# A change to a kernel

A Trainium2 kernel in raw Bass. Each change is traced through the code before it is run; then its result is given, and at the end why.

## The inputs

From the reference program:

~~~python
D_MODEL = 2048
BATCH = 1
SEQ = 256
DEPTH = 1
SGU_WIDTH = D_MODEL // 2
SGU_CHUNK = 128
SGU_GROUPS = 8
SGU_GROUP_DIM = SGU_WIDTH // SGU_GROUPS
HY_WIDTH = D_MODEL // 2
HY_ORDER = 2
HY_SHORT = 3
HY_EMB = 33
HY_BANDS = (HY_EMB - 1) // 2
HY_FILTER_HIDDEN = 64
HY_DIRS = 2
HY_DECAY_TARGET = 1e-2
HY_FAST_DECAY = 0.3
HY_SLOW_DECAY = 1.5
HY_FILTER_INIT_SCALE = 0.05
N_BRANCHES = 2
D_FF = 4 * D_MODEL
IN_WIDTH = 2 * SGU_WIDTH + (HY_ORDER + 1) * HY_WIDTH + N_BRANCHES * D_MODEL
N_MOD = 6
DEEPNORM_ALPHA = (2.0 * DEPTH) ** 0.25
DEEPNORM_BETA = (8.0 * DEPTH) ** -0.25
LN_EPS = 1e-5
DEPTH_2 = 2
PLE_DIM = 256
POOL_EXPAND = 2
E_POOL = POOL_EXPAND * D_MODEL
POOL_WINDOWS = (2, 4, 8, 16)
N_POOL_GROUPS = len(POOL_WINDOWS)
G_POOL = E_POOL // N_POOL_GROUPS
N_HEADS = D_MODEL // 128
Q_RANK = 512
KV_RANK = 512
NOPE_DIM = 128
ROPE_DIM = 64
V_DIM = 128
QK_DIM = NOPE_DIM + ROPE_DIM
E_MLA = N_HEADS * V_DIM
ROPE_THETA = 10000.0
Q_BLOCK = 128
NEG_INF = -1e30
def setup_inputs(seed=0):
    out = dict(first_inputs(seed))
    for name, value in second_inputs(seed + 1).items():
        if name != "x":
            out[name + "_2"] = value
    return out
def setup_inputs(seed=0):
    import zlib
    import numpy as np
    out = dict(_drawn_inputs(seed))
    spreads = {}
    factors = {'b_ada': 4.589,
     'b_in': 8.0,
     'sgu_ln_g': 8.0,
     'sgu_ln_b': 8.0,
     'sgu_b': 8.0,
     'hy_conv_b': 8.0,
     'hy_w1': 5.372,
     'hy_b1': 8.0,
     'hy_w2': 4.528,
     'hy_b2': 8.0,
     'hy_freq': 8.0,
     'hy_w3': 4.513,
     'b_o': 4.278,
     'b_m1': 8.0,
     'b_m2': 3.976,
     'post_norm_2': 2.74,
     'pool_scale_2': 3.306,
     'mla_q_norm_2': 5.577,
     'mla_kv_norm_2': 3.804,
     'ple_norm_2': 23.172}
    for name, (base, spread) in spreads.items():
        noise = np.random.default_rng([zlib.crc32(name.encode()), seed]).standard_normal(out[name].shape)
        drawn = base * np.exp(spread * noise) if base else spread * noise
        out[name] = __import__('jax').numpy.asarray(drawn.astype(out[name].dtype))
    for name, factor in factors.items():
        out[name] = (out[name] * factor).astype(out[name].dtype)
    return out
~~~

## The kernel

This version passes the check below. Parts that the changes do not touch are left out, as marked.

~~~python
from contextlib import ExitStack
import math
import numpy as np
import concourse.bass as bass
from concourse import mybir
from concourse.alu_op_type import AluOpType as ALU
F32 = mybir.dt.float32
F32R = mybir.dt.float32r
I32 = mybir.dt.int32
ACT = mybir.ActivationFunctionType
AX = mybir.AxisListType
ds = bass.ds
P = 128
S = 256
D = 2048
KT = D // P
# ... lines 17 to 121 left out
        self.first, self.rounds, self.chunks = first, rounds, chunks
        self.pattern = "".join(f + r for f, r in chunks)
# ... lines 124 to 153 left out
def stages():
# ... lines 155 to 157 left out
    first = 0
    for name, rounds, chunks in STREAM:
# ... lines 160 to 174 left out
def block_kernel(nc, a, out):
    ctx = ExitStack()
    ST = stages()
    def sem(name):
        return ctx.enter_context(nc.semaphore(name))
# ... lines 180 to 185 left out
    res = at("res", 64, [2, D])
    x_hi = at("x_hi", 80, [KT, S], F32R)
    xT = at("xT", 80, [KT, S])
    x_lo = at("x_lo", 96, [KT, S], F32R)
# ... lines 190 to 277 left out
    y_fm = [at(f"y_fm{i}", 190 + 4 * i, [4, S]) for i in range(2)]
    bias_bc = [at(f"bias_bc{i}", kb, [CH]) for i, kb in enumerate((198, 200, 168, 170))]
    ident = at("ident", 202, [P])
# ... lines 281 to 283 left out
    mod = at("mod", 203.5, [6, KT])
# ... lines 285 to 310 left out
    ps = ctx.enter_context(nc.psum_tensor("ps", [P, 8, CH], F32))
    fm_ps = [ps[:, 4 + 2 * g:6 + 2 * g, :].rearrange("p a (b s) -> p (a b) s", s=S) for g in range(2)]
# ... lines 313 to 323 left out
    mod_ready = sem("mod_ready")
    pair_empty = sem("pair_empty")
    fm_full = sem("fm_full")
    fm_empty = sem("fm_empty")
# ... lines 328 to 359 left out
    s_step = sem("s_step")
# ... lines 361 to 385 left out
    gate_stored = [sem(f"gate_stored{i}") for i in range(2)]
    gate_loaded = [sem(f"gate_loaded{i}") for i in range(2)]
    mix_ready = sem("mix_ready")
    mix_turned = sem("mix_turned")
    x_again = sem("x_again")
    normed_ready = sem("normed_ready")
    bias_o_in = sem("bias_o_in")
    ln_in = [sem(f"ln_in{i}") for i in range(2)]
# ... lines 394 to 399 stand in the diff
    tile_full = sem("tile_full")
    tile_scaled = sem("tile_scaled")
    tile_hi = sem("tile_hi")
    tile_lo = sem("tile_lo")
    g2_ready = sem("g2_ready")
    ff_ready = sem("ff_ready")
    ln2_in = sem("ln2_in")
    res_ready = sem("res_ready")
# ... lines 408 to 415 left out
    direct_hi = sem("direct_hi")
# ... lines 417 to 448 left out
    DIRECT = dict(mixed=0, ln1=4, ln2=12, pooled=20, scaled=28, p=36, h=(37, 51), h2=41, q=45, kv=46, o=47)
# ... lines 450 to 453 left out
    def chunk_end(st, i, c):
        pattern = "".join(f + r for f, r in st.chunks[:c + 1])
# ... lines 456 to 497 left out
    def _(sync):
        def load(st, i, j, src):
            slot = st.slot(j)
            kind = st.pattern[j]
# ... lines 502 to 593 left out
        st = ST["in_vu"]
        for j, kind in enumerate(st.pattern):
# ... lines 596 to 612 left out
        st = ST["mix"]
        w = b = 0
        for j, kind in enumerate(st.pattern):
# ... lines 616 to 622 left out
        st = ST["w_o"]
        w = 0
        for j, kind in enumerate(st.pattern):
# ... lines 626 to 656 left out
        def chunks(st, w, col):
# ... lines 658 to 662 left out
        st = ST["pool_g"]
# ... lines 664 to 682 left out
        st = ST["mla_in"]
# ... lines 684 to 710 left out
    def _(pool):
        steps = [0]
        def then(ins):
            steps[0] += 1
            ins.then_inc(g_step, 1)
            pool.wait_ge(g_step, steps[0])
# ... lines 717 to 740 left out
        pool.wait_ge(fm_full, 2)
        load_spec(0)
        pool.wait_ge(mod_ready, 1)
# ... lines 744 to 746 left out
        pool.wait_ge(fm_full, 3)
# ... lines 748 to 750 left out
        for i in range(4):
            if i >= 2:
                pool.wait_ge(mix_ready, i - 1)
            if i < 2:
                pool.wait_ge(fm_full, 4)
# ... lines 756 to 769 left out
        pool.dma_start(res[:], a["x"][0].rearrange("(t p) n -> p t n", p=P)).then_inc(x_again, 16)
        pool.wait_ge(normed_ready, 2)
# ... lines 772 to 775 left out
        pool.wait_ge(fm_empty, 12)
        load_ln(0)
        pool.wait_ge(fm_full, 28)
# ... lines 779 to 782 left out
        pool.wait_ge(half_used, end(ST["m2"]))
        pool.dma_start(ln2_g[:], a["ln2_g"][0].partition_broadcast(P)).then_inc(ln2_in, 16)
        pool.dma_start(ln2_b[:], a["ln2_b"][0].partition_broadcast(P)).then_inc(ln2_in, 16)
        pool.wait_ge(normed_ready, 5)
        pool.dma_start(pool_r[:], a["k_pool"].partition_broadcast(P)).then_inc(pool_in, 16)
        pool.wait_ge(fm_full, 47)
# ... lines 789 to 794 left out
        for b in (0, 2):
            nc.gpsimd.affine_select(out=mask[:, b], in_=mask[:, b], compare_op=ALU.is_ge, fill=NEG, base=0,
                                    pattern=[[-1, P]], channel_multiplier=1).then_inc(mask_ready, 1)
# ... lines 798 to 800 left out
    def _(pe):
        mm = nc.tensor.matmul
        def products(st, i, j, half, kt, hi, lo, banks, first, last, tiles=(0, 1)):
            slot = st.half_slot(j, half)
            pe.wait_ge(lo_split, st.half(i, j) + half + 1)
            for c in range(2):
                wh, wl = (w[slot][:, c * CH:(c + 1) * CH] for w in (w_hi, w_lo))
                k = kt + c if isinstance(kt, int) else kt[0]
                start, stop = (first and c == 0, last and c == 1) if isinstance(kt, int) else (first, last)
                for t in tiles:
                    bank = banks(c, t)
                    xh, xl = (x(k)[:, t * P:(t + 1) * P] if callable(x) else x[:, k, t * P:(t + 1) * P]
                              for x in (hi, lo))
                    mm(bank, xh, wl, start=start, stop=False)
                    mm(bank, xh, wh, start=False, stop=False)
                    ins = mm(bank, xl, wh, start=False, stop=stop)
            if 1 in tiles:
                ins.then_inc(half_used, 1)
            elif last and half == 1:
                ins.then_inc(first_done, 1)
        def idle_turns(bank, n):
            for _ in range(n):
                nc.tensor.transpose(ps[:, bank, 0:P], ident[:], ident[:])
        def pair(m):
            return lambda c, t: ps[:, 2 * m + t, :]
        def chunk(st, i, c, m, m_static, hi, lo, kts=KT, middle=None, early=None):
# ... lines 827 to 840 left out
        def units(st, i, m, hi, lo, which, tiles=(0, 1), c=0, ready=None):
            base = sum(len(f + r) for f, r in st.chunks[:c])
            loads = [base + j for j, kind in enumerate("".join(st.chunks[c])) if kind == "w"]
# ... lines 844 to 850 left out
        def split_units(st, i, m, hi, lo, which, c=0, ready=None):
            units(st, i, m, hi, lo, which[:-2], c=c, ready=ready)
            for t in range(2):
                units(st, i, m, hi, lo, which[-2:], (t,), c=c, ready=ready)
        def turned_chunk(st, m, g, turn_q, hi, lo, ahead=False):
            for q in range(2):
                if q or not ahead:
                    turn_q(q)
            pe.wait_ge(pair_empty, m - 1)
            for u in range(4):
                pe.wait_ge(fm_empty, g + u - 3)
# ... lines 862 to 884 stand in the diff
                                          res[:, t, (4 * q + k) * P:(4 * q + k + 1) * P], ident[:])
            return ins
        def turn_tile_0(g):
            pe.wait_ge(fm_empty, g - 5)
            pe.wait_ge(normed_first, 1)
            turn_tile(g, 0, 0).then_inc(tile_full, 1)
        def tiles_apart_chunk(st, m, g, n):
            loads = [j for j, kind in enumerate("".join(st.chunks[0])) if kind == "w"]
            pe.wait_ge(pair_empty, m - 1)
            turn_tile_0(g)
            idle_turns(2 * (m % 2) + 1, 10)
            def tile_0(half):
                pe.wait_ge(tile_lo, half + 1)
                products(st, 0, loads[0], half, 2 * half, x_hi, x_lo, pair(m % 2), half == 0, False, (0,))
            def normed_turn(q):
                pe.wait_ge(normed_ready, n + q + 1)
                turn(g + q, res, q)
            def unit_half(u, half, tiles=(0, 1)):
                if half:
                    pe.wait_ge(fm_empty, g + u - 3)
                else:
                    pe.wait_ge(normed_half, n + u + 1)
                products(st, 0, loads[u], half, 4 * u + 2 * half, x_hi, x_lo, pair(m % 2), u + half == 0,
                         u + half == 4, tiles)
            tile_0(0)
            pe.wait_ge(normed_ready, n + 1)
            turn_tile(g, 0, 1).then_inc(fm_full, 1)
            tile_0(1)
            normed_turn(1)
            unit_half(0, 0, (1,))
            unit_half(0, 1, (1,))
            unit_half(1, 0)
            normed_turn(2)
            unit_half(1, 1)
            normed_turn(3)
            for u in (2, 3):
                unit_half(u, 0)
                unit_half(u, 1)
# ... lines 923 to 955 left out
        def turn(g, src, q, slot=None):
            slot = g % 2 if slot is None else slot
            if not isinstance(g, int) or g >= 6:
                pe.wait_ge(fm_empty, g - 5)
            for k in range(4):
                for t in range(2):
                    ins = nc.tensor.transpose(fm_ps[slot][:, k, t * P:(t + 1) * P],
                                              src[:, t, (4 * q + k) * P:(4 * q + k + 1) * P], ident[:])
            ins.then_inc(fm_full, 1)
        def turn_heads(g, q):
            pe.wait_ge(fm_empty, g - 5)
# ... lines 967 to 970 left out
            ins.then_inc(fm_full, 1)
# ... lines 972 to 1003 left out
        st = ST["first"]
        def group_half(q, c, half, first=None, last=None):
# ... lines 1006 to 1008 left out
        def group_unit(q, c, first=None, last=None):
# ... lines 1010 to 1067 left out
        st = ST["in_vu"]
# ... lines 1069 to 1071 left out
        st = ST["in_h"]
# ... lines 1073 to 1083 left out
        st = ST["in_h2"]
# ... lines 1085 to 1089 left out
        def turn_signal(n):
            b, o = n // 2, n % 2
            if n == 0:
                pe.wait_ge(fm_empty, 2)
# ... lines 1094 to 1102 left out
        def forward(n):
            pe.wait_ge(tm_lo, n + 1)
            if n == 0:
                pe.wait_ge(mod_ready, 1)
# ... lines 1107 to 1126 left out
        def turn_back(n):
# ... lines 1128 to 1132 left out
            ins.then_inc(fm_full if n % 2 else hy_i, 1)
        st = ST["in_g"]
# ... lines 1135 to 1144 left out
        st = ST["mix"]
        pe.wait_ge(fm_empty, 2)
        for i in range(4):
# ... lines 1148 to 1150 left out
            if i == 1:
                pe.wait_ge(ada_added, 16 * 2)
                pe.wait_ge(fm_empty, 4)
# ... lines 1154 to 1157 left out
            if i:
                pe.wait_ge(mod_ready, 2)
                pe.wait_ge(mix_ready, i)
                turn(8 + i - 1, mixed[(i - 1) % 2], 0)
        st = ST["w_o"]
        def mixed_turned(u):
            pe.wait_ge(fm_empty, 5 + u)
        pe.wait_ge(pair_empty, 25)
        units(st, 0, 26, x_hi, x_lo, range(2), ready=mixed_turned)
        pe.wait_ge(mix_ready, 4)
        turn(11, mixed[1], 0)
        units(st, 0, 26, x_hi, x_lo, range(2, 4), ready=mixed_turned)
        for c in (1, 2, 3):
            pe.wait_ge(pair_empty, 26 + c - 1)
# ... lines 1172 to 1189 stand in the diff
                        pe.wait_ge(pair_empty, n + 30)
                        turn(n + 15, ff_stage[1 - c], 0, slot=(1 + c) % 2)
            return body
        rounds(pe, st, m1_round(st, 0))
        rounds(pe, ST["m1b"], m1_round(ST["m1b"], 8))
        st = ST["m2"]
        def m2_chunk(c, which, many=units):
            many(st, c, 46 + c, x_hi, x_lo, which, ready=lambda u: pe.wait_ge(fm_lo, 7 + 16 * c + u))
# ... lines 1198 to 1203 left out
        pe.wait_ge(fm_empty, 28)
# ... lines 1205 to 1211 left out
        st = ST["pool_u"]
# ... lines 1213 to 1226 left out
        def pool_g_round(i):
            pe.wait_ge(fm_empty, i * 2 + 34)
# ... lines 1229 to 1243 left out
        st = ST["pool_out"]
# ... lines 1245 to 1249 left out
        pe.wait_ge(fm_empty, 47)
# ... lines 1251 to 1255 left out
        ins.then_inc(fm_full, 1)
        units(st, 0, 74, pooled_hi, pooled_lo, range(2, 7))
        pe.wait_ge(fm_empty, 48)
# ... lines 1259 to 1262 left out
        pe.wait_ge(fm_empty, 49)
# ... lines 1264 to 1271 left out
        st = ST["mla_in"]
        pe.wait_ge(pair_empty, 85)
        for u in range(4):
            pe.wait_ge(fm_empty, 54 + u)
# ... lines 1276 to 1282 left out
        st = ST["k_pe"]
        pe.wait_ge(pair_empty, 87)
        for half in range(2):
# ... lines 1286 to 1311 left out
        pe.wait_ge(fm_empty, 58)
# ... lines 1313 to 1376 left out
        pe.wait_ge(fm_empty, 59)
# ... lines 1378 to 1385 left out
        st = ST["mla_g"]
# ... lines 1387 to 1401 left out
        st = ST["w_out"]
        pe.wait_ge(pair_empty, 106)
        for u in range(4):
# ... lines 1405 to 1407 left out
            pe.wait_ge(fm_empty, 60 + u)
# ... lines 1409 to 1418 left out
    def _(act):
        steps = [0]
        def then(ins):
            steps[0] += 1
            ins.then_inc(s_step, 1)
            act.wait_ge(s_step, steps[0])
# ... lines 1425 to 1427 left out
        def round_half(st, i, j, half):
# ... lines 1429 to 1434 left out
            nc.scalar.copy(by_ktile(st, w_hi[st.half_slot(j, half)][:, 0:n]), raw_half(st, j, half)).then_inc(hi_split, 1)
# ... lines 1436 to 1445 left out
        def run(st, i, hook, before=None, tail=None):
# ... lines 1447 to 1460 left out
        def no(i, c):
            pass
        def direct(g, hi, scale=None, slot=None):
            act.wait_ge(fm_full, g - 3)
            bank = fm_ps[g % 2 if slot is None else slot]
            if scale is None:
                ins = nc.scalar.copy(hi, bank)
            else:
# ... lines 1469 to 1474 stand in the diff
                act.wait_ge(mod_ready, 4)
            for k in range(2):
                n = 4 * q + k
                ins = nc.scalar.activation(y_fm[q % 2][:, k, s], fm_ps[g % 2][:, k, s], ACT.Identity,
                                           scale=scale[:, n:n + 1], bias=bias[:, n:n + 1])
            then(ins)
            nc.scalar.copy(x_hi[:, 4 * q:4 * q + 2, s], y_fm[q % 2][:, 0:2, s]).then_inc(direct_hi, 1)
            act.wait_ge(y_ready, q + 1 if g < 16 else q + 5)
            nc.scalar.copy(x_hi[:, 4 * q + 2:4 * q + 4, s], y_fm[q % 2][:, 2:4, s]).then_inc(direct_hi, 1)
        def affine(scale, bias, q):
# ... lines 1485 to 1499 left out
        nc.scalar.activation(hid_dif[HID:P, :], hid_arg[HID:P, :], ACT.Sin, scale=-1.0).then_inc(hid_sin, 1)
        def spectrum_out(it, m):
            act.wait_ge(spec_mm, 2 * it + m + 1)
            bank = spec_bank(it, m)
            nc.scalar.copy(spec_out[it][:, 2 * m:2 * m + 2], ps[:, bank:bank + 2, :]).then_inc(spec_copied, 1)
# ... lines 1505 to 1508 left out
        def columns_load():
# ... lines 1510 to 1514 left out
            act.dma_start(ident[:], a["k_ident"]).then_inc(ident_in, 16)
        def group_hi(q, half):
# ... lines 1517 to 1521 left out
            for k in (2 * half, 2 * half + 1):
                n = 4 * q + k
                ins = nc.scalar.activation(y_fm[q % 2][:, k], xT[:, n], ACT.Identity, scale=mod[:, 1, n:n + 1],
                                           bias=mod[:, 0, n:n + 1])
# ... lines 1526 to 1530 left out
        st = ST["first"]
# ... lines 1532 to 1562 left out
        nc.scalar.copy(part_u[:], ps[:, 6:8, :]).then_inc(part_kept, 1)
# ... lines 1564 to 1578 left out
        def round_dft(m):
# ... lines 1580 to 1583 left out
            nc.scalar.copy(dft_hi[:, m:m + 2, :, part], dft[:, m:m + 2, :, part]).then_inc(dft_round, 1)
# ... lines 1585 to 1587 left out
        def conv_center(n):
# ... lines 1589 to 1601 left out
            for ct in range(4):
                ins = nc.scalar.activation(hy[n // 3][:, n % 3, ct], z[:, ct], ACT.Identity,
                                           scale=conv_column("w", n, ct, 1), bias=conv_column("b", n, ct))
# ... lines 1605 to 1616 left out
        st = ST["in_h"]
# ... lines 1618 to 1632 left out
        def inverse_copy(n):
            act.wait_ge(inv_mm, n + 1)
            nc.scalar.copy(y_tm[:], ps[:, 4:6, :]).then_inc(inv_kept, 1)
        def in_g(i, c):
            n = 2 * i + c
            if n == 0:
                act.wait_ge(fm_full, 2)
                for q in range(2):
                    nc.scalar.copy(ya_hi[:, 4 * q:4 * q + 4, :], fm_ps[q]).then_inc(fm_hi, 1)
                conv_center(5)
            else:
                if c:
                    act.wait_ge(hy_f, i + 1)
                    nc.scalar.copy(hy_odd[:], ps[:, 5:8:2, :]).then_inc(odd_copied, 1)
# ... lines 1647 to 1651 left out
        def signal_copy(n):
            act.wait_ge(tm_full, n + 1)
            nc.scalar.copy(hy_hi[:], ps[:, 6:8, :]).then_inc(tm_ready, 1)
        def round_products(n):
            for m in range(2):
# ... lines 1657 to 1660 left out
                nc.scalar.copy(prod_hi[m][:], prod_re[:] if m == 0 else spec[:, 2:4]).then_inc(hy_round, 1)
        def yb_round(b):
            act.wait_ge(hy_gated, 2 * b + 2)
            nc.scalar.copy(hy_r[b][:, 1], hy[b][:, 0]).then_inc(fm_hi, 1)
        st = ST["in_g"]
# ... lines 1666 to 1669 left out
        def mix_hook(_, c):
# ... lines 1671 to 1674 left out
            elif c == 3:
                act.wait_ge(ada_summed, 2)
                act.wait_ge(mod_ready, 1)
                nc.scalar.copy(acc[0][:], ps[:, 4:8, :].rearrange("p a n -> p (a n)")).then_inc(mod_ready, 1)
            elif c % 2 == 0 and c >= 4:
                mixed_operand(c // 2 - 2)
        def mixed_operand(i):
            direct(8 + i, x_hi[:, 4 * i:4 * i + 4])
        run(ST["mix"], 0, mix_hook)
        run(ST["w_o"], 0, lambda i, c: mixed_operand(2) if c == 0 else warm_root() if c == 3 else None,
            tail=lambda i, c: mixed_operand(3) if c == 0 else None)
        def root_of_tile(t, known, done, count):
            act.wait_ge(known, count)
# ... lines 1688 to 1700 stand in the diff
        def relu2(n, c):
            wait_apart(act, fm_full, n + 13)
            if isinstance(n, int) and n == 0:
                act.wait_ge(fm_empty, 12)
            for k in range(4):
                ins = nc.scalar.activation(ff[:, ds(n * 4 + k, 1)], fm_ps[c][:, k:k + 1], ACT.Relu,
                                           bias=fm_a[:, ds(n * 4 + k, 1)])
            ins.then_inc(fm_empty, 1)
            wait_apart(act, fm_empty, n + 13)
            nc.scalar.activation(ff[:, ds(n * 4, 4)], ff[:, ds(n * 4, 4)], ACT.Square).then_inc(ff_ready, 1)
        def ln_operand(g, q, scale, bias):
# ... lines 1712 to 1719 stand in the diff
            if isinstance(i, int) and i == 0:
                run_at(ST["m1a"], 0, {4: m1_start, 6: ln_operand(12, 2, mod[:, 4], mod[:, 5]),
                                      8: ln_operand(12, 3, mod[:, 4], mod[:, 5])})
            else:
                run(ST["m1a"], i, m1_hook(0))
        rounds(act, ST["m1a"], m1a_round)
        rounds(act, ST["m1b"], lambda i: run(ST["m1b"], i, m1_hook(8)))
        def ff_round(c, u):
            if c == 0:
                act.wait_ge(ff_ready, u + 1)
            nc.scalar.copy(x_hi[:, 4 * (u % 4):4 * (u % 4) + 4], ff[:, 4 * u:4 * u + 4]).then_inc(fm_hi, 1)
# ... lines 1731 to 1738 left out
        def gate2_copy():
            act.wait_ge(ada_summed, 4)
            nc.scalar.copy(acc[0][:], ps[:, 4:8, :].rearrange("p a n -> p (a n)")).then_inc(g2_ready, 1)
        run_at(ST["m2"], 0, ff_rounds(0, {2: lambda: relu2(14, 0), 4: lambda: relu2(15, 1), 8: gate2_copy}))
        for c in (1, 2, 3):
            run_at(ST["m2"], c, ff_rounds(c, {8: warm_root} if c == 3 else {}))
        def pool_u_hook(i, c):
            n = i * 2 + c
            if n >= 3:
                pool_round(n - 3)
        def pool_copy(n):
            act.wait_ge(fm_full, 33 + n)
            nc.scalar.copy(pool_src[2 if n == 7 else n % 2][:], fm_ps[n % 2]).then_inc(fm_empty, 1)
        def pool_round(n):
            act.wait_ge(pooled, n + 1)
# ... lines 1754 to 1760 stand in the diff
                h_squares(0, n, 0, squares_out)
        def h_squares(which, c, ready, junk):
            act.wait_ge(res_ready, ready + c + 1)
            for t in range(2):
                nc.scalar.activation(junk[:, t, cols(c)], res[:, t, cols(c)], ACT.Square,
                                     accum_out=h_ss[:, which, t, c:c + 1]).then_inc(h_sq, 1)
        def root_of_sum(k):
            act.wait_ge(rms_sum, k + 1)
            nc.scalar.activation(rms[:, k, 1], rms[:, k, 0], ACT.Sqrt, scale=1.0 / D, bias=eps[:, 0:1]) \
                .then_inc(rms_root, 1)
        run_at(ST["pool_u"], 0, {1: lambda: root_of_tile(0, var_first, std_first, 1), 3: tile_operand, 4: pool_start, 6: ln_operand(32, 2, mod[:, 0], mod[:, 1]),
# ... lines 1772 to 1776 left out
        def pool_sigmoid(i, c):
# ... lines 1778 to 1783 left out
            for t in range(2):
                ins = nc.scalar.activation(pool_gate[:, t], ps[:, 2 + t, :], ACT.Sigmoid,
                                           scale=rms[:, RMS_X2, 2, t:t + 1])
# ... lines 1787 to 1817 left out
        def proj_copy(layer, n):
# ... lines 1819 to 1822 left out
            nc.scalar.copy(proj[layer][:, :, cols(n)], ps[:, 2 * (m % 2):2 * (m % 2) + 2, :]).then_inc(pair_empty, 1)
        def h_operand(layer, q):
            hi = (x2_hi, x_hi)[layer]
# ... lines 1826 to 1828 left out
        def gate_sigmoid(layer, c, tiles=(0, 1)):
# ... lines 1830 to 1838 left out
            for t in tiles:
                ins = nc.scalar.activation(gate_sig_tm[c % 2][:, t], pair_bank(m, t), ACT.Sigmoid,
                                           scale=rms[:, RMS_H[layer], 2, t:t + 1])
# ... lines 1842 to 1931 left out
        def head_exp(h):
# ... lines 1933 to 1935 left out
            for t in range(2):
                blocks = slice(t, 2 * t + 1)
                nc.scalar.activation(prob[h % 2][:, blocks], score[h % 2][:, blocks], ACT.Exp,
                                     bias=sm_max[:, h % 4, t:t + 1], accum_out=sm_sum[:, h % 4, t:t + 1]) \
# ... lines 1940 to 1959 left out
        def mla_sigmoid(c):
# ... lines 1961 to 1964 left out
            for t in range(2):
                ins = nc.scalar.activation(mla_sig[c][:, t], pair_bank(m, t), ACT.Sigmoid,
                                           scale=rms[:, RMS_H2, 2, t:t + 1])
# ... lines 1968 to 1988 left out
    def _(dve):
        steps = [0]
        tt, tsc, stt = nc.vector.tensor_tensor, nc.vector.tensor_scalar, nc.vector.scalar_tensor_tensor
        def then(ins):
            steps[0] += 1
            ins.then_inc(v_step, 1)
            dve.wait_ge(v_step, steps[0])
# ... lines 1996 to 2004 left out
        def run_at(st, i, hooks, ada=None):
# ... lines 2006 to 2018 left out
        def add_ada(st, i, j, block_n, kk):
            dve.wait_ge(raw_full[st.slot(j)], st.landed(i, j))
            done = st.before("a", i, j)
# ... lines 2022 to 2028 left out
        def run(st, i, hook, ada=None, before=None, tail=None):
# ... lines 2030 to 2047 left out
        def direct_rest(g, d, hi, lo, scale=None):
# ... lines 2049 to 2068 left out
        def hidden(layer):
            dve.wait_ge(hid_mm, layer + 1)
            part = slice(0, P if layer else HID)
            bias, freq = hid_cols[part, layer:layer + 1], hid_cols[part, 2:3]
# ... lines 2073 to 2122 left out
        def out_of_pair(done, m, out_):
# ... lines 2124 to 2128 left out
            bias = bias_bc[slot][:].unsqueeze(1).to_broadcast([P, 2, CH])
            bank = 2 * m if m < 4 else 2 * (m % 2)
            if m == 3:
                dve.wait_ge(part_kept, 1)
                then(tt(part_u[:], part_u[:], bias, ALU.add))
                bias = part_u[:]
            tt(out_, ps[:, bank:bank + 2, :], bias, ALU.add).then_inc(pair_empty, 1)
        def vu_out(m):
            done = first_half(3, m, 1) if m < 3 else end(ST["in_vu"])
# ... lines 2138 to 2313 left out
        def signal_rest(n):
            if n == 0:
                dve.wait_ge(conv_done, 6)
                dve.wait_ge(ada_summed, 1)
                nc.vector.tensor_copy(mod[:, 2], ps[:, 4, 0:KT]).then_inc(mod_ready, 1)
            dve.wait_ge(tm_ready, n + 1)
            tt(hy_lo[:], ps[:, 6:8, :], hy_hi[:].bitcast(F32), ALU.subtract).then_inc(tm_lo, 1)
        def products_rest(n):
            for m in range(2):
                dve.wait_ge(hy_round, 2 * n + m + 1)
                src = prod_re[:] if m == 0 else spec[:, 2:4]
                tt(prod_lo[m][:], src, prod_hi[m][:].bitcast(F32), ALU.subtract).then_inc(hy_split, 1)
        def regate(n):
            b, o = n // 2, n % 2
            if o:
                dve.wait_ge(fm_full, 3 + b)
# ... lines 2330 to 2336 left out
            if o:
                ins.then_inc(fm_empty, 1)
                dve.wait_ge(fm_empty, 3 + b)
# ... lines 2340 to 2342 left out
        def yb_rest(b):
            dve.wait_ge(fm_hi, 7 + b)
            tt(hy_r[b][:, 2], hy[b][:, 0], hy_r[b][:, 1].bitcast(F32), ALU.subtract).then_inc(fm_lo, 1)
        def in_g(i, c):
            n = 2 * i + c
            if n == 0:
                for q in range(2):
                    dve.wait_ge(fm_hi, 5 + q)
                    tt(ya_lo[:, 4 * q:4 * q + 4, :], fm_ps[q], ya_hi[:, 4 * q:4 * q + 4, :].bitcast(F32), ALU.subtract) \
                        .then_inc(fm_empty, 1)
# ... lines 2353 to 2359 left out
        st = ST["in_g"]
# ... lines 2361 to 2365 left out
        st = ST["mix"]
        def mix_out(i, branch):
# ... lines 2368 to 2370 left out
            if branch == 0:
                dve.wait_ge(gate_loaded[n], 32 * (i // 2 + 1))
                if i >= 2:
                    dve.wait_ge(fm_full, 3 + i)
                tt(mixed[n][:], banks, gate_in[n][:, 0], ALU.mult).then_inc(pair_empty, 1)
            else:
                tt(mix_b[:], banks, gate_in[n][:, 1], ALU.mult).then_inc(pair_empty, 1)
                dve.wait_ge(pair_empty, 18 + 2 * i + 2)
                tt(mixed[n][:], mixed[n][:], mix_b[:], ALU.add).then_inc(mix_ready, 1)
# ... lines 2380 to 2396 left out
        def branch_add(which, st, c, tiles=(0, 1), between=None):
            part = slice(tiles[0], tiles[-1] + 1)
            wait_chunk(dve, st, c, tiles[-1])
            m = M_LN[which] + c
            gate = acc[0][:, cols(c)]
            ins = tt(tmp[:, part], ps[:, 2 * (m % 2):2 * (m % 2) + 2, :][:, part],
                     gate.unsqueeze(1).to_broadcast([P, len(tiles), CH]), ALU.mult)
            if tiles[-1]:
                ins.then_inc(pair_empty, 1)
                dve.wait_ge(pair_empty, m + 1)
            else:
                then(ins)
            then(tt(res[:, part, cols(c)], res[:, part, cols(c)], tmp[:, part], ALU.add))
            if between:
                between()
            for t in tiles:
                ins = nc.vector.bn_stats(stats[:, t, c, :], res[:, t, cols(c)])
            if c == 3:
                then(ins)
                for t in tiles:
                    ins = nc.vector.bn_aggr(mv[:, t], stats[:, t].rearrange("p a b -> p (a b)"))
                if tiles[-1]:
                    ins.then_inc(var_ready, 1)
                elif which:
                    ins.then_inc(var_first, 1)
        def o_prepare(c):
            if c == 0:
                dve.wait_ge(mod_ready, 2)
# ... lines 2425 to 2442 left out
        def normalize(q):
            for t in range(2):
                part = res[:, t, cols(q)]
                ins = tsc(part, part, mv[:, t, 0:1], rstd[:, 1, t:t + 1], ALU.subtract, ALU.mult)
            ins.then_inc(normed_ready, 1)
        def normalize_tile(q, t):
            part = res[:, t, cols(q)]
            return tsc(part, part, mv[:, t, 0:1], rstd[:, 1, t:t + 1], ALU.subtract, ALU.mult)
        def inverse_of_tile(t, done, count):
            dve.wait_ge(done, count)
            then(nc.vector.reciprocal(rstd[:, 1, t:t + 1], rstd[:, 0, t:t + 1]))
# ... lines 2454 to 2469 stand in the diff
                n = 4 * q + k
                ins = tsc(y_fm[q % 2][:, k, s], fm_ps[g % 2][:, k, s], scale[:, n:n + 1], bias[:, n:n + 1],
                          ALU.mult, ALU.add)
            ins.then_inc(y_ready, 1)
        def affine_rest(q, d, s=slice(0, S)):
            for k, done in ((0, normed_half), (2, fm_empty)):
                dve.wait_ge(direct_hi, d + 2 * q + 1 + k // 2)
                part = slice(4 * q + k, 4 * q + k + 2)
                tt(x_lo[:, part, s], y_fm[q % 2][:, k:k + 2, s], x_hi[:, part, s].bitcast(F32), ALU.subtract) \
                    .then_inc(done, 1)
        def copy_pair(st, i, c, slot, to, free=None):
            dve.wait_ge(half_used, chunk_end(st, i, c))
            if free is not None:
                dve.wait_ge(fm_full, free)
# ... lines 2484 to 2496 left out
        def ln1_first(q):
            affine_first(12 + q, q, mod[:, 4], mod[:, 5])
        def ln1_rest(q):
            affine_rest(q, DIRECT["ln1"])
        def first_norm():
            branch_add(0, ST["w_o"], 3, (1,))
            inv_std(1)
            for q in range(2):
                normalize(q)
            dve.wait_ge(ada_summed, 3)
            dve.wait_ge(mod_ready, 2)
            tsc(mod[:, 3], ps[:, 0, 0:KT], 1.0, None, ALU.add).then_inc(mod_ready, 1)
            dve.wait_ge(mod_ready, 3)
            tt(mod[:, 4], mod[:, 3], fm_b[:, COL["ln1_g"]:COL["ln1_g"] + KT], ALU.mult)
# ... lines 2511 to 2518 stand in the diff
            normalize(2)
        def m1a_round(i):
            ada = lambda i, n: (5, i * 4 + n)
            if isinstance(i, int) and i == 0:
                run_at(ST["m1a"], 0, {0: lambda: branch_add(0, ST["w_o"], 3, (0,)), 2: first_norm, 3: second_norm,
                                      4: lambda: normalize(3), 5: lambda: ln1_first(2), 6: lambda: ln1_rest(2),
                                      7: lambda: ln1_first(3), 8: lambda: ln1_rest(3),
                                      12: lambda: m1_out(ST["m1a"], 0, 0, 0)}, ada)
# ... lines 2527 to 2530 left out
        def ff_rest(c, u):
            dve.wait_ge(fm_hi, 9 + 16 * c + u)
            s = 4 * (u % 4)
            tt(x_lo[:, s:s + 4], ff[:, 4 * u:4 * u + 4], x_hi[:, s:s + 4].bitcast(F32), ALU.subtract).then_inc(fm_lo, 1)
# ... lines 2535 to 2543 left out
        def ff_prepare(c):
# ... lines 2545 to 2547 left out
            gain, shift, bias = (lnp[c % 2][:, n] for n in range(3))
# ... lines 2549 to 2552 left out
            tt(part, part, wide(shift), ALU.add).then_inc(prep_done, 1)
# ... lines 2554 to 2564 left out
        def pool_rest(n):
            dve.wait_ge(direct_hi, DIRECT["pooled"] + n + 1)
            then(tt(pooled_lo[:, 4 * n:4 * n + 4], pool_val[:], pooled_hi[:, 4 * n:4 * n + 4].bitcast(F32), ALU.subtract))
        def pool_levels(n, levels):
            if 0 in levels:
                dve.wait_ge(fm_empty, 33 + n)
# ... lines 2571 to 2577 left out
        def pool_mean(n):
# ... lines 2579 to 2584 left out
            stt(out=pool_val[:, :, w - 1:S], in0=pool_sum[:, :, w - 1:S], scalar=1.0 / w, in1=u[:, :, w - 1:S],
                op0=ALU.mult, op1=ALU.subtract).then_inc(pooled, 1)
# ... lines 2587 to 2596 left out
        def pool_u_out(n):
            dve.wait_ge(half_used, chunk_end(ST["pool_u"], n // 2, n % 2))
            if n >= 2:
                dve.wait_ge(fm_full, 31 + n)
            for t in range(2):
                ins = tsc(u_stage[n % 2][:, t], pair_bank(n, t), rms[:, RMS_X2, 2, t:t + 1], None, ALU.mult)
            ins.then_inc(pair_empty, 1)
        def ln2_first(q):
            affine_first(32 + q, q, mod[:, 0], mod[:, 1])
        def ln2_rest(q):
# ... lines 2607 to 2620 stand in the diff
            normalize(2)
        def x2_out(n):
            if n == 0:
                dve.wait_ge(ln2_in, 32)
            dve.wait_ge(fm_full, 29 + n)
            part = res[:, :, cols(n)]
            then(tt(part, part, wide(ln2_g[:, cols(n)]), ALU.mult))
            tt(part, part, wide(ln2_b[:, cols(n)]), ALU.add).then_inc(res_ready, 1)
# ... lines 2629 to 2651 left out
        def pool_product(i, c):
# ... lines 2653 to 2655 left out
            if not isinstance(n, int) or n >= 2:
                dve.wait_ge(fm_full, n + 39)
# ... lines 2658 to 2663 left out
        def pool_g_hook(i, c):
# ... lines 2665 to 2675 left out
            if c == 1:
                if i == 0:
                    dve.wait_ge(fm_full, 40)
# ... lines 2679 to 2717 left out
        def h_rest(layer, q):
            hi, lo = ((x2_hi, x2_lo), (x_hi, x_lo))[layer]
# ... lines 2720 to 2724 left out
        def gate_add(layer, c, tiles=(0, 1)):
            dve.wait_ge(pair_empty, M_GATE[layer] + c + 1 + (tiles == (1,)))
# ... lines 2727 to 2729 left out
            tt(res[:, part, cols(c)], res[:, part, cols(c)], gated, ALU.add).then_inc(res_ready, 1)
# ... lines 2731 to 2799 left out
        def rotate(x1, x2, cos, sin, scratch, done=None):
# ... lines 2801 to 2897 left out
        def o_rest(q):
            hi, lo = (x_hi[:, 4 * q:4 * q + 4], x_lo[:, 4 * q:4 * q + 4]) if q else (o0_hi[:], o0_lo[:])
# ... lines 2900 to 2926 left out
~~~

## The check

Each version is built for the chip and then run in the instruction-level simulator with its race detector on. The run must end, and the outputs must be finite and agree with the reference within bounds. A version can fail by a data race, a semaphore race, a deadlock, NaN or inf, wrong values, a read of memory that it has not written, or a refusal by the build. The simulator fills memory that was never written with NaN and refuses most reads of bytes that still belong to an earlier tile. The race detector takes semaphore waits and drains, with what follows from them, as order. Queue order serves between TensorE's matmuls and transposes, except in the row-tile case below; on another engine it does not order a compute instruction's write after an earlier compute instruction's read, whatever the distance. It also counts as data races, when nothing orders them, two engines on one PSUM bank and 32-partition quadrant, reads included; two matmuls from different row tiles of one tiling mode into one bank and quadrant; and two Pool instructions in which different Q7 cores both read or both write the same 16 partitions, the cores being counted from each operand's start partition. A wait on an engine's compute instruction covers its earlier compute instructions. Most reads of SBUF or PSUM bytes last written under another tensor's name are refused, padding included.

## Change 1, to the kernel above

~~~diff
--- before.py
+++ after.py
@@ -394,6 +394,9 @@
     prep_done = sem("prep_done")
     y_ready = sem("y_ready")
     normed_half = sem("normed_half")
+    pair_scaled = sem("pair_scaled")
+    pair_hi = sem("pair_hi")
+    pair_lo = sem("pair_lo")
     var_first = sem("var_first")
     std_first = sem("std_first")
     normed_first = sem("normed_first")
@@ -862,23 +865,34 @@
                 units(st, 0, m, hi, lo, (u,))
                 if u < 2:
                     turn_q(u + 2)
-        def normed_chunk(st, m, g, turn_q, first):
-            pattern = "".join(st.chunks[0])
-            loads = [j for j, kind in enumerate(pattern) if kind == "w"]
+        def first_tiles_chunk(st, m, g):
+            loads = [j for j, kind in enumerate("".join(st.chunks[0])) if kind == "w"]
+            def normed_turn(q):
+                pe.wait_ge(normed_ready, q + 1)
+                turn(g + q, res, q)
+            def unit_half(u, half, tiles=(0, 1)):
+                if tiles == (0,):
+                    pe.wait_ge(pair_lo, half + 1)
+                elif half:
+                    pe.wait_ge(fm_empty, g + u - 3)
+                else:
+                    pe.wait_ge(normed_half, u + 1)
+                products(st, 0, loads[u], half, 4 * u + 2 * half, x_hi, x_lo, pair(m % 2), u + half == 0,
+                         u + half == 4, tiles)
             pe.wait_ge(pair_empty, m - 1)
-            for q in range(2):
-                turn_q(q)
-            idle_turns(2 * (m % 2) + 1, 8)
-            for u in range(4):
-                for half in range(2):
-                    if half:
-                        pe.wait_ge(fm_empty, g + u - 3)
-                    else:
-                        pe.wait_ge(normed_half, first + u + 1)
-                    products(st, 0, loads[u], half, 4 * u + 2 * half, x_hi, x_lo, pair(m % 2), u + half == 0,
-                             u + half == 4)
-                if u < 2:
-                    turn_q(u + 2)
+            normed_turn(0)
+            normed_turn(1)
+            idle_turns(2 * (m % 2) + 1, 4)
+            for t in range(2):
+                unit_half(0, 0, (t,))
+                unit_half(0, 1, (t,))
+            unit_half(1, 0)
+            normed_turn(2)
+            unit_half(1, 1)
+            normed_turn(3)
+            for u in (2, 3):
+                unit_half(u, 0)
+                unit_half(u, 1)
         def turn_tile(g, q, t):
             for k in range(4):
                 ins = nc.tensor.transpose(fm_ps[g % 2][:, k, t * P:(t + 1) * P],
@@ -1172,18 +1186,13 @@
             (units if c < 3 else split_units)(st, 0, 26 + c, x_hi, x_lo, range(4), c=c)
         pe.wait_ge(pair_empty, 29)
         ada_sum(4, 0)
-        def turn_normed(g, q, n):
-            pe.wait_ge(normed_ready, n + q + 1)
-            turn(g + q, res, q)
         st = ST["m1a"]
-        def turn_first(q):
-            turn_normed(12, q, 0)
         def m1_round(st, before):
             def body(i):
                 for c in range(2):
                     n = i * 2 + (before + c)
                     if isinstance(n, int) and n == 0:
-                        normed_chunk(st, 30, 12, turn_first, 0)
+                        first_tiles_chunk(st, 30, 12)
                     else:
                         chunk(st, i, c, n + 30, c, x_hi, x_lo)
                     if not isinstance(n, int) or n > 0:
@@ -1469,6 +1478,13 @@
                 for k in range(4):
                     ins = nc.scalar.activation(hi[:, k], bank[:, k], ACT.Copy, scale=scale[:, k:k + 1])
             ins.then_inc(direct_hi, 1)
+        def operand_pairs(g, t, scale, bias, scaled, hi):
+            s = slice(t * P, (t + 1) * P)
+            for k in (0, 2):
+                then(nc.scalar.activation(y_fm[0][:, k, s], fm_ps[g % 2][:, k, s], ACT.Identity,
+                                          scale=scale[:, k:k + 1], bias=bias[:, k:k + 1]))
+                act.wait_ge(*scaled[k // 2])
+                nc.scalar.copy(x_hi[:, k:k + 2, s], y_fm[0][:, k:k + 2, s]).then_inc(hi, 1)
         def direct_affine(g, q, scale, bias, s=slice(0, S)):
             act.wait_ge(fm_full, g - 3)
             if g == 12:
@@ -1688,13 +1704,7 @@
             nc.scalar.activation(rstd[:, 0, t:t + 1], mv[:, t, 1:2], ACT.Sqrt, bias=eps[:, 1:2]).then_inc(done, 1)
         def tile_operand():
             act.wait_ge(tile_full, 1)
-            for k in range(2):
-                ins = nc.scalar.activation(y_fm[0][:, k, 0:P], fm_ps[0][:, k, 0:P], ACT.Identity,
-                                           scale=mod[:, 0, k:k + 1], bias=mod[:, 1, k:k + 1])
-            then(ins)
-            nc.scalar.copy(x_hi[:, 0:2, 0:P], y_fm[0][:, 0:2, 0:P]).then_inc(tile_hi, 1)
-            act.wait_ge(tile_scaled, 1)
-            nc.scalar.copy(x_hi[:, 2:4, 0:P], y_fm[0][:, 2:4, 0:P]).then_inc(tile_hi, 1)
+            operand_pairs(32, 0, mod[:, 0], mod[:, 1], ((tile_scaled, 1), (tile_scaled, 2)), tile_hi)
         def root_of_var(n):
             act.wait_ge(var_ready, n + 1)
             nc.scalar.activation(rstd[:, 0], mv[:, :, 1], ACT.Sqrt, bias=eps[:, 1:2]).then_inc(std_ready, 1)
@@ -1712,8 +1722,11 @@
             return lambda: direct_affine(g + q, q, scale, bias)
         def m1_start():
             root_of_var(1)
-            for q in range(2):
-                direct_affine(12 + q, q, mod[:, 4], mod[:, 5])
+            act.wait_ge(fm_full, 9)
+            act.wait_ge(mod_ready, 4)
+            operand_pairs(12, 0, mod[:, 4], mod[:, 5], ((pair_scaled, 1), (pair_scaled, 2)), pair_hi)
+            operand_pairs(12, 1, mod[:, 4], mod[:, 5], ((pair_scaled, 3), (y_ready, 1)), direct_hi)
+            direct_affine(13, 1, mod[:, 4], mod[:, 5])
         def m1_hook(base):
             return lambda i, c: relu2(i * 2 + (base + c - 2), c)
         def m1a_round(i):
@@ -1754,7 +1767,8 @@
             nc.scalar.copy(pooled_hi[:, 4 * n:4 * n + 4], pool_val[:]).then_inc(direct_hi, 1)
         def pool_start():
             root_of_tile(1, var_ready, std_ready, 3)
-            direct_affine(32, 0, mod[:, 0], mod[:, 1], slice(P, S))
+            act.wait_ge(fm_full, 29)
+            operand_pairs(32, 1, mod[:, 0], mod[:, 1], ((tile_scaled, 3), (y_ready, 5)), direct_hi)
             direct_affine(33, 1, mod[:, 0], mod[:, 1])
         def x2_squares(c):
             for n in (c, c + 1):
@@ -2454,16 +2468,16 @@
         def first_tile_norm():
             inverse_of_tile(0, std_first, 1)
             normalize_tile(0, 0).then_inc(normed_first, 1)
-        def tile_blocks():
-            dve.wait_ge(tile_full, 1)
-            for k in (2, 3):
-                ins = tsc(y_fm[0][:, k, 0:P], fm_ps[0][:, k, 0:P], mod[:, 0, k:k + 1], mod[:, 1, k:k + 1],
-                          ALU.mult, ALU.add)
-            ins.then_inc(tile_scaled, 1)
-        def tile_rest(k):
-            dve.wait_ge(tile_hi, 1 + k // 2)
-            tt(x_lo[:, k:k + 2, 0:P], y_fm[0][:, k:k + 2, 0:P], x_hi[:, k:k + 2, 0:P].bitcast(F32), ALU.subtract) \
-                .then_inc(tile_lo, 1)
+        def pair_blocks(g, t, scale, bias, scaled):
+            s = slice(t * P, (t + 1) * P)
+            for k in (1, 3):
+                tsc(y_fm[0][:, k, s], fm_ps[g % 2][:, k, s], scale[:, k:k + 1], bias[:, k:k + 1], ALU.mult, ALU.add) \
+                    .then_inc(scaled[k // 2], 1)
+        def pair_rest(k, t, hi, count, done):
+            s = slice(t * P, (t + 1) * P)
+            dve.wait_ge(hi, count)
+            tt(x_lo[:, k:k + 2, s], y_fm[0][:, k:k + 2, s], x_hi[:, k:k + 2, s].bitcast(F32), ALU.subtract) \
+                .then_inc(done, 1)
         def affine_first(g, q, scale, bias, s=slice(0, S)):
             dve.wait_ge(fm_full, g - 3)
             for k in (2, 3):
@@ -2511,8 +2525,13 @@
             then(tt(mod[:, 5], mod[:, 3], fm_b[:, COL["ln1_b"]:COL["ln1_b"] + KT], ALU.mult))
             tt(mod[:, 5], mod[:, 5], mod[:, 2], ALU.add).then_inc(mod_ready, 1)
             dve.wait_ge(mod_ready, 4)
-            ln1_first(0)
-            ln1_rest(0)
+            dve.wait_ge(fm_full, 9)
+            pair_blocks(12, 0, mod[:, 4], mod[:, 5], (pair_scaled, pair_scaled))
+            pair_rest(0, 0, pair_hi, 1, pair_lo)
+            pair_rest(2, 0, pair_hi, 2, pair_lo)
+            pair_blocks(12, 1, mod[:, 4], mod[:, 5], (pair_scaled, y_ready))
+            pair_rest(0, 1, direct_hi, DIRECT["ln1"] + 1, normed_half)
+            pair_rest(2, 1, direct_hi, DIRECT["ln1"] + 2, fm_empty)
         def second_norm():
             ln1_first(1)
             ln1_rest(1)
@@ -2607,14 +2626,17 @@
             affine_rest(q, DIRECT["ln2"])
         def third_norm():
             dve.wait_ge(fm_empty, 28)
-            tile_blocks()
-            branch_add(1, ST["m2"], 3, (1,), lambda: tile_rest(0))
-            tile_rest(2)
+            dve.wait_ge(tile_full, 1)
+            pair_blocks(32, 0, mod[:, 0], mod[:, 1], (tile_scaled, tile_scaled))
+            branch_add(1, ST["m2"], 3, (1,), lambda: pair_rest(0, 0, tile_hi, 1, tile_lo))
+            pair_rest(2, 0, tile_hi, 2, tile_lo)
             inverse_of_tile(1, std_ready, 3)
             normalize_tile(0, 1).then_inc(normed_ready, 1)
             normalize(1)
-            affine_first(32, 0, mod[:, 0], mod[:, 1], slice(P, S))
-            affine_rest(0, DIRECT["ln2"], slice(P, S))
+            dve.wait_ge(fm_full, 29)
+            pair_blocks(32, 1, mod[:, 0], mod[:, 1], (tile_scaled, y_ready))
+            pair_rest(0, 1, direct_hi, DIRECT["ln2"] + 1, normed_half)
+            pair_rest(2, 1, direct_hi, DIRECT["ln2"] + 2, fm_empty)
         def fourth_norm():
             ln2_first(1)
             ln2_rest(1)
~~~

### Trace

1. The diff, in order.
   - Semaphores: `pair_scaled`, `pair_hi`, `pair_lo` are added.
   - PE: `normed_chunk` becomes `first_tiles_chunk` (round 0 of m1a, m=30, g=12). Unit 0 runs tile by tile, gated by `pair_lo`, `normed_half` and `fm_empty`; `idle_turns` drops from 8 to 4.
   - PE: `turn_normed` and `turn_first` go; their waits move into `normed_turn`.
   - ACT: `operand_pairs` is new. It takes columns 0 and 2 of `fm_ps[g % 2]` into `y_fm[0]`, then copies pairs into `x_hi`.
   - ACT: `tile_operand`, `m1_start` and `pool_start` call it.
   - DVE: `pair_blocks` (columns 1 and 3) and `pair_rest` replace `tile_blocks` and `tile_rest`; `first_norm` and `third_norm` use them.

2. New semaphores: can a wait be met by the wrong increment? `pair_scaled` is raised only by DVE: twice for t=0 (columns 1, 3) and once for t=1 (column 1), giving 1, 2, 3. ACT waits for 1, 2, 3 in that order. `pair_hi` is raised only by ACT (1, 2), and DVE waits for 1 then 2. `pair_lo` is raised only by DVE (1, 2), and PE waits `half + 1`. Each has a single producer with increasing targets, so no ambiguity is found here.

3. Older counters around m1. Previously q=0 gave `direct_hi` two increments, `y_ready` one, `normed_half` one and `fm_empty` one. Now t=0 uses the `pair_*` names, and t=1 gives `direct_hi` 2 (values 5 and 6, since `DIRECT["ln1"]` is 4), `y_ready` 1 (column 3), `normed_half` 1 and `fm_empty` 1. `pair_rest(0, 1, direct_hi, DIRECT["ln1"] + 1, ...)` waits for 5 and the next for 6. These totals are unchanged, and later targets such as `normed_half` 2 for u=1 still agree.

4. Does the handshake hang? For t=0, ACT runs column 0, then waits `pair_scaled` 1, which DVE raises without waiting for ACT. ACT raises `pair_hi` 1; DVE, having issued columns 1 and 3, waits for that and subtracts. ACT runs column 2, waits `pair_scaled` 2 (already issued), and raises `pair_hi` 2. For t=1, DVE issues columns 1 and 3 after both subtractions; ACT needs `pair_scaled` 3 and `y_ready` 1, both from those instructions. PE needs `pair_lo` 1 and 2, then `normed_half` 1 and `fm_empty` 9. `normed_turn(0)` and `normed_turn(1)` wait `normed_ready` 1 and 2, which `first_norm` raises in `normalize(q)` before DVE waits `fm_full` 9. No cycle appears in the printed lines.

5. PE products. `unit_half(0, 0, (0,))` starts both banks' tile 0 with `start` true, as t=0 maps to `ps[:, 0, :]` and t=1 to `ps[:, 1, :]` for m=30. So the second `start` goes to another bank and does not clear the first group's bits. `half_used` rises only when 1 is in `tiles`, so once per half; `first_done` needs `last`, which is false for unit 0. Unit 3's second half has `u + half == 4`, so `stop` falls there. The idle turns land in bank 1 before its `start` matmul. This part closes.

6. Which PSUM banks do the two engines read in the new split? `ps` is `[P, 8, CH]` F32 over 8 banks of 2 KiB, so CH is 512. `fm_ps[0]` is `ps[:, 4:6, :]` rearranged `"p a (b s) -> p (a b) s"` with s=256, so b=2 and the column index is 2a+b. Columns 0 and 1 lie in bank 4; columns 2 and 3 lie in bank 5. Tile t only selects 128 fp32 within the column, not a bank.

   The removed code gave ACT `for k in range(2)` (bank 4) and DVE `for k in (2, 3)` (bank 5), so each engine had its own bank. The new code gives ACT `for k in (0, 2)` and DVE `for k in (1, 3)`, so both engines read bank 4 and both read bank 5.

7. Is the first such pair ordered? ACT in `m1_start`: `act.wait_ge(fm_full, 9)`, `act.wait_ge(mod_ready, 4)`, then the activation reads `fm_ps[0][:, 0, 0:128]`, bank 4, all 128 partitions. DVE in `first_norm`: `dve.wait_ge(mod_ready, 4)`, `dve.wait_ge(fm_full, 9)`, then `tsc` reads `fm_ps[0][:, 1, 0:128]`, bank 4, all partitions.

   Could a later wait order them? ACT waits `*scaled[k // 2]` only after its column 0 read, so it orders the copy and not that read. `then` raises `s_step`, which only ACT waits on there. DVE's `pair_rest` waits `pair_hi` only after both `tsc` instructions have been issued. Neither read precedes the other by any wait. The Trainium skill's PSUM page states that two engines on one bank and quadrant at once raise a collision, reads against reads included, whether or not the columns are disjoint. The check counts it as a data race.

8. Further pairs. For t=0, ACT's column 2 read (bank 5) comes after `pair_scaled` 1, but DVE's column 3 `tsc` follows that increment unordered. For t=1, `pair_rest(2, 0, pair_hi, 2, ...)` orders DVE after ACT's t=0 reads, yet ACT's column 0 and DVE's column 1 are again free against each other in bank 4.

   At g=32, `tile_operand` and `third_norm` both start from `tile_full` 1 on `fm_ps[0]`, with the same split. `pool_start` repeats it after `fm_full` 29. The counts there are `tile_scaled` 1, 2, 3 and `y_ready` 5, which agree.

9. Data in SBUF: column 0 and 2 slices of `y_fm[0]` are written by ACT, 1 and 3 by DVE. The `x_hi` copy follows `then` and the `scaled` wait, and the subtraction follows the hi count. So values are correctly ordered; tile slices `0:128` and `128:256` are disjoint. No NaN or stale read follows from these lines.

10. Weighing: counts, waits and accumulation groups close, and the build sees only legal operand shapes with one PSUM input per instruction. The fault met first is the unordered ACT and DVE read of bank 4 in `m1_start` against `first_norm`. It is unordered on every schedule, and it precedes the repeats at g=32. The forecast is a data race by PSUM bank conflict.

Verdict before the run: it fails with a data race (chance of passing: 4 in 100).

### Result

The version failed with a data race.

~~~text
PsumBankConflict: PSUM bank conflict (core 0): Activation READ(ps) and the earlier DVE READ(ps) both use PSUM bank 4, partitions 0-31, and nothing orders them: the earlier instruction is DVE instruction #599 and engine Activation is only synchronized with DVE instructions through #598.
Prior Instruction I-19618 : DVE TensorScalarPtr wait:S[fm_full]>=9 out=[dt.float32@y_fm0_181_set+256:[[1024, 128], [1, 128]]] in=[dt.float32@ps_set+2304:[[4096, 128], [1, 128]], dt.float32@mod_190_set+65:[[96, 128], [1, 1]], dt.float32@mod_190_set+81:[[96, 128], [1, 1]]] op0=AluOpType.mult reverse0=False op1=AluOpType.add reverse1=False apply_transpose=False is_tensor_scalar_addr=False is_scalar_tensor_tensor=False is_tensor_tensor_scan=False negate_second_output=False  update:S[pair_scaled]++1
Current Instruction I-15859 : ACT Activation wait:S[mod_ready]>=4 out=[dt.float32@y_fm0_181_set:[[1024, 128], [1, 128]]] in=[dt.float32@ps_set+2048:[[4096, 128], [1, 128]], dt.float32@mod_190_set+80:[[96, 128], [1, 1]], dt.float32@mod_190_set+64:[[96, 128], [1, 1]], 0] func=ActivationFunctionType.Identity  update:S[s_step]++1
~~~

## Trying a fix

Steps 6 and 7 already found this fault. ps_set+2304, read by DVE #599, is column 1, and ps_set+2048, read by Activation, is column 0; both lie in bank 4. ACT covers DVE only through #598. Splitting columns as 0, 2 and 1, 3 must give way to bank ownership in both helpers.

~~~diff
--- before.py
+++ after.py
@@ -1481,7 +1481,9 @@
         def operand_pairs(g, t, scale, bias, scaled, hi):
             s = slice(t * P, (t + 1) * P)
+            for k in range(2):
+                ins = nc.scalar.activation(y_fm[0][:, k, s], fm_ps[g % 2][:, k, s], ACT.Identity,
+                                           scale=scale[:, k:k + 1], bias=bias[:, k:k + 1])
+            then(ins)
             for k in (0, 2):
-                then(nc.scalar.activation(y_fm[0][:, k, s], fm_ps[g % 2][:, k, s], ACT.Identity,
-                                          scale=scale[:, k:k + 1], bias=bias[:, k:k + 1]))
                 act.wait_ge(*scaled[k // 2])
                 nc.scalar.copy(x_hi[:, k:k + 2, s], y_fm[0][:, k:k + 2, s]).then_inc(hi, 1)
@@ -2471,7 +2473,7 @@
         def pair_blocks(g, t, scale, bias, scaled):
             s = slice(t * P, (t + 1) * P)
-            for k in (1, 3):
+            for k in (2, 3):
                 tsc(y_fm[0][:, k, s], fm_ps[g % 2][:, k, s], scale[:, k:k + 1], bias[:, k:k + 1], ALU.mult, ALU.add) \
-                    .then_inc(scaled[k // 2], 1)
+                    .then_inc(scaled[k - 2], 1)
         def pair_rest(k, t, hi, count, done):
             s = slice(t * P, (t + 1) * P)
~~~

ACT now reads only bank 4 and DVE only bank 5, at g=12 and g=32 and for both tiles. Every semaphore keeps its increments and targets. The first copy follows ACT's own columns through s_step; the second follows column 3 through scaled[1]. PE refills fm_ps[0] only after fm_empty or normed_ready, which cover both engines' reads. The remaining risk is a second fault in left-out uses of y_fm or the counters that this race hid. Chance of passing: 88 in 100.

The patched version passed the check.

The pass bears out the bank split as the cause; the patched version was not run on a chip. The patch cures the fault. The forecast's "Every semaphore keeps its increments" is false: `then(ins)` now raises `s_step` once per `operand_pairs` call, where it was twice, and its own count follows. Its "must give way to bank ownership" is too strict: waits that order the two engines' reads of each bank would also meet the rule. Given up is the sharing of each pair by two engines; the first copy still waits for DVE's column 2, which it does not read.

## Why change 1 failed

Rule (the PSUM page of the Trainium skill, and the check): two engines on one PSUM bank and 32-partition quadrant must be ordered, reads against reads included. Before the change no such order was needed here, since ACT took the two columns of one bank and DVE the two of the other.

A chip is exposed too: the skill page measured ScalarE-read against VectorE-read raising `PSUM_COLLISION` with wrong data when the accesses overlap, disjoint columns included. This kernel was not run on a chip.

The trace in hindsight. Right cause: step 6 found the bank split, and step 7 showed that no wait orders the two reads.

Step 5 has a false sentence: "`unit_half(0, 0, (0,))` starts both banks' tile 0". That call starts only `ps[:, 0, :]`; bank 1 is started by `unit_half(0, 0, (1,))`. The step's conclusion about the groups survives.

Step 8's repeats at g=32 and at t=1 were not reported separately. The patched version separates the banks there too, because `operand_pairs` and `pair_blocks` serve both places. The pass agrees with steps 2 to 4 on the waits between engines, whose counts the patch leaves as they were.

To carry over. When a change redistributes blocks of a PSUM tile between engines, work out each block's bank from the tile's layout, and look for a wait, or a chain of waits, that orders any two accesses by different engines, reads or writes, that now share a bank and quadrant.
